# A change to a kernel

A Trainium2 kernel in raw Bass. Each change is traced through the code before it is run; then its result is given, and at the end why.

## The inputs

From the reference program:

~~~python
D_MODEL = 1024
BATCH = 1
SEQ = 256
DEPTH = 2
N_META = 16
BLOCK = 128
PAD = BLOCK - N_META
ROPE_THETA = 10000.0
NORM_EPS = 1e-6
MASK_VALUE = -1e30
MLA_HEADS = 8
MLA_Q_LORA = 256
MLA_KV_LORA = 128
MLA_NOPE = 64
MLA_ROPE = 32
MLA_V = 64
MLA_QK = MLA_NOPE + MLA_ROPE
SB_HEADS = 8
SB_HEAD_DIM = 64
DIFF_HEADS = 4
DIFF_HEAD_DIM = 64
DIFF_V_DIM = 2 * DIFF_HEAD_DIM
N_BRANCHES = 3
MLA_OUT = MLA_HEADS * MLA_V
SB_OUT = SB_HEADS * SB_HEAD_DIM
DIFF_QK = DIFF_HEADS * 2 * DIFF_HEAD_DIM
DIFF_OUT = DIFF_HEADS * DIFF_V_DIM
BRANCH_WIDTH = MLA_OUT + SB_OUT + DIFF_OUT
D_FF = 4 * D_MODEL
IN_SIZES = (MLA_Q_LORA, MLA_KV_LORA, MLA_ROPE,
            SB_OUT, SB_OUT, SB_OUT,
            DIFF_QK, DIFF_QK, DIFF_OUT,
            N_BRANCHES * D_MODEL)
IN_COLS = sum(IN_SIZES)
MOBA_HEAD_DIM = 128
MOBA_HEADS = D_MODEL // (2 * MOBA_HEAD_DIM)
MOBA_BLOCK = 256
MOBA_TOPK = 3
MOBA_QBLOCK = 32
GLA_DV = 128
GLA_HEADS = D_MODEL // (2 * GLA_DV)
GLA_DK = GLA_DV // 2
def setup_inputs(seed=0):
    out = dict(first_inputs(seed))
    for name, value in second_inputs(seed + 1).items():
        if name != "x":
            out[name + "_2"] = value
    return out
def setup_inputs(seed=0):
    import zlib
    import numpy as np
    out = dict(_drawn_inputs(seed))
    spreads = {}
    factors = {'mla_cq_norm_g': 8.0,
     'mla_ckv_norm_g': 6.136,
     'mla_q_norm_g': 8.0,
     'mla_k_norm_g': 7.693,
     'diff_q_norm_g': 3.447,
     'diff_k_norm_g': 3.57,
     'diff_out_norm_g': 3.11,
     'gate_b': 6.011,
     'rpe_bias_2': 10.772,
     'ev_gk_b_2': 8.0,
     'ev_norm_2': 27.923,
     'od_a_log_2': 3.989,
     'od_norm_2': 34.313}
    for name, (base, spread) in spreads.items():
        noise = np.random.default_rng([zlib.crc32(name.encode()), seed]).standard_normal(out[name].shape)
        drawn = base * np.exp(spread * noise) if base else spread * noise
        out[name] = __import__('jax').numpy.asarray(drawn.astype(out[name].dtype))
    for name, factor in factors.items():
        out[name] = (out[name] * factor).astype(out[name].dtype)
    return out
~~~

## The kernel

This version passes the check below. Parts that the changes do not touch are left out, as marked.

~~~python
import math
from contextlib import contextmanager
import numpy as np
import concourse.bass as bass
from concourse import mybir
F32 = mybir.dt.float32
ALU = mybir.AluOpType
ACT = mybir.ActivationFunctionType
AX = mybir.AxisListType.X
P = 128
D = 1024
DC = D // P
SEQ = 256
META = 16
T = META + SEQ
DEPTH = 2
# ... lines 17 to 26 left out
NE, TOPK, NG = 64, 6, 8
ROUTED_SCALE = 2.5
ALPHA = float((2 * DEPTH) ** 0.25)
# ... lines 30 to 32 left out
CAP = 64
NOV = SEQ * TOPK // (CAP + 1) + 1
NENT = NE + NOV
STATIC = 6
OUTSIDE = 512
# ... lines 38 to 49 left out
def shape_constants():
# ... lines 51 to 81 left out
    gk = np.ones((P, SEQ))
# ... lines 83 to 85 left out
    j = np.arange(SEQ)
    oh[rpe_bucket(SEQ - 1 - j), j] = 1
    c["bucket_rev"] = oh
    c["before"] = i[:, None] < i[None]
    c["iota"] = np.broadcast_to(np.arange(SEQ)[None], (P, SEQ))
    c["token"] = np.arange(P)[:, None] + np.array([[0, P]]) - OUTSIDE
# ... lines 92 to 99 left out
CONST_W = [("ident", P), ("ones", P), ("causal_add", SW), ("strict_neg", SW), ("strict_add", SW), ("scan_keep", SW),
           ("mla_cos", 48), ("mla_sin", 48), ("df_cos", 96), ("df_sin", 96), ("mb_add", 384), ("cum", P),
           ("chunk_ones", P), ("strictT", P), ("levelT", 6 * P), ("gla_causalT", CH), ("gla_keep", SEQ),
           ("bucket_rev", 512), ("before", P), ("iota", SEQ), ("token", 2), ("entry", NOV)]
# ... lines 104 to 111 left out
def dense_parts():
# ... lines 113 to 115 left out
    for L in range(DEPTH):
# ... lines 117 to 137 left out
class Done:
    def __init__(self, nc, name, known):
        self.sem, self.n, self.known = nc.alloc_semaphore(name), 0, known.get(name, {})
        self.at, self.turns, self.loop = {}, {}, None
    def up(self, instruction, *what):
        instruction.then_inc(self.sem, 1)
        self.n += 1
        if what:
            self.at[what] = self.n
        return self.n
    def mark(self, *what):
        self.at[what] = self.n
    def of(self, *what):
        return self.known.get(what, 1)
    def so_far(self):
        if self.loop is None:
            return self.n
        what, i = self.loop
        return self.n + self.turns_of(*what) * i
    def turns_of(self, *what):
        return self.known.get(("turns",) + what, 1)
# ... lines 159 to 174 left out
def build(nc, io, out_ap, known):
    te, ve, ac, po, sp = nc.tensor, nc.vector, nc.scalar, nc.gpsimd, nc.sync
# ... lines 177 to 179 left out
    RTR, GKW, RPE = sb("RTR", [P, DEPTH, DC, NE], F32), sb("GKW", [16, 256], F32), sb("RPE", [32, 4], F32)
    NTI = sb("NTI", [P, DEPTH], mybir.dt.int32)
    EIDI = sb("EIDI", [P, DEPTH, 4 + NOV], mybir.dt.int32)
    LAM = sb("LAM", [P, 8], F32)
    X, H = sb("X", [P, DC, T], F32), sb("H", [P, DC, T], F32)
    MODS = sb("MODS", [P, 6 + DEPTH * 48], F32)
    MOD = MODS[:, 6:].rearrange("p (l c) -> p l c", l=DEPTH)
# ... lines 187 to 192 left out
    first_loads, later_loads = nc.alloc_semaphore("first_loads"), nc.alloc_semaphore("later_loads")
    dense = Ring(WD, 4, [nc.alloc_semaphore(f"dense_landed{s}") for s in range(4)])
    experts = [Ring(WM, 6, [nc.alloc_semaphore(f"expert_landed{s}_{L}") for s in range(6)]) for L in range(DEPTH)]
    tails = [[nc.alloc_semaphore(f"tail_landed{s}_{L}") for s in (1, 2)] for L in range(DEPTH)]
    ADA = 3
    ada_landed = [nc.alloc_semaphore(f"ada_landed{s}") for s in range(ADA)]
    skew_stored, skew_loaded = nc.alloc_semaphore("skew_stored"), nc.alloc_semaphore("skew_loaded")
    stored = nc.alloc_semaphore("stored")
    EPOCHS = DEPTH + 1
# ... lines 202 to 230 left out
    S = SEQ
# ... lines 232 to 243 left out
    SVT = flat(wm_flat[:, 8 * T:], 1536, 3, 8)
    A2 = A1 + 8 * T + 1536
    DQ, DK, DV = area(A2, 3, 8, 64), area(A2 + 1536, 3, 8, 64), area(A2 + 3072, 3, 4, 128)
    DQT, DKT = area(A2 + 4608, 4, T), area(A2 + 4608 + 4 * T, 4, T)
    ROPE_D = WM[:, ADA + 1:ADA + 3].rearrange("p s w -> p (s w)")
    A3 = A0 + 4800
    GATES = [flat(wm_flat[:, 2 * WSLOT:2 * WSLOT + 12 * T], 12 * T, 12), area(A3, 12, T)]
    MG, TM = area(A3 + 12 * T, DC, T), area(A3 + 20 * T, T)
    def gates(c, n=1):
        return GATES[c // 12][:, c % 12:c % 12 + n, :]
    BESIDE_MLA, BESIDE_SB, BESIDE_DF = (2, 1, 1, 2, 1, 1, 2, 1, 1), (4, 4, 4, 4, 4, 5, 5, 6, 6), (2, 1, 1, 1, 1)
    def in_turn(*order):
        for steps, n in order:
            for _ in range(n):
                yield next(steps, None)
    def beside_sb(dq, dk, dv, rope_dq, rope_dk, gate, dqt, dkt):
        yield from in_turn((dq, 6), (dk, 6), (rope_dq, 1), (gate, 1), (dv, 1), (gate, 1), (rope_dq, 1), (dv, 1), (gate, 1),
                           (dv, 1), (rope_dq, 1), (gate, 1), (dv, 1), (rope_dk, 1), (gate, 1), (rope_dk, 1), (dv, 1), (gate, 1),
                           (dv, 1), (rope_dk, 1), (gate, 2), (dqt, 4), (gate, 2), (dkt, 4))
    F, RL = area(0, 32, T), area(32 * T, 8, T)
    SQF = area(0, DC, T)
    WA = [WORK[:, SW * j:SW * (j + 1)] for j in range(8)]
    PT0 = [WORK[:, 8 * SW + j * 656:8 * SW + j * 656 + T] for j in range(2)]
    PT1 = [WORK[:, 8 * SW + j * 656 + T:8 * SW + (j + 1) * 656] for j in range(2)]
    E_MIX, E_MQ, E_MK, E_MV = area(0, DC, S), area(2048, 4, S), area(3072, 4, S), area(4096, 2, 512)
    E_GQ, E_GK, E_GV, E_GG = area(5120, 2, S), area(5632, 2, S), area(6144, 2, 512), area(7168, 4, S)
    E_GL, E_RB, E_RPB, E_BIAS = area(8192, S), area(8448, 4, 512), area(10496, 4, P), area(11008, 4, 384)
    E_PB = [area(12544 + 384 * j, 384) for j in range(2)]
    E_PT = [area(13312 + 384 * j, 384) for j in range(2)]
    E_LG, E_BC, E_KE, E_QE, E_KN = [area(14080 + 512 * j, 2, S) for j in range(5)]
    E_DL, E_KNT, E_OG = area(16640, 2, 4), area(16648, 2, S), area(17160, 4, S)
    E_ATM, E_STA = area(18184, 4, 2, CH), area(18696, 2, P)
    skew = nc.dram_tensor("skew", (P, 4, 512), F32, kind="Internal").ap()
    O_MIX, O_GATE, O_KV, O_QC = area(0, DC, S), area(2048, 8, S), area(4096, 16, S), area(8192, 8, S)
    O_BA, O_BETA, O_GD, O_SP, O_EA = (area(10240, 2, 16), area(10272, 2, 8), area(10288, 2, 8), area(10304, 2, 8),
                                     area(10320, 8))
    O_STATE, O_SMALL = area(10328, 8, P), area(11352, 2, 32)
    O_KEEP = 11416
    O_RAW = [area(O_KEEP + j * (S + 3), S + 3) for j in range(2)]
    h_flat = H.rearrange("p a b -> p (a b)")
    def tiles_of(a, n):
        return [a[:, DC * P * j:DC * P * (j + 1)].rearrange("p (a b) -> p a b", a=DC) for j in range(n)]
    O_BUF = [tiles_of(AR[:, O_KEEP:O_KEEP + 8 * DC * P], 8) + tiles_of(h_flat, 2), tiles_of(wm_flat, 10)]
    LN_SQ = area(0, DC, S)
    def odd_tiles(t):
        GB, BB, RW, KBG, VB, KEND, TI, TT, AM, XX = O_BUF[t]
        return AM, VB, XX, TT, RW, KEND, GB
    class At:
        def __init__(self):
            self.at = 0
        def get(self, *dims):
            self.at += int(np.prod(dims))
            return area(self.at - int(np.prod(dims)), *dims)
    ar = At()
    M_SC, M_SE, M_WT = ar.get(2, NE), ar.get(2, 72), ar.get(2, NE)
    M_G8, M_GS, M_GM = ar.get(2, 8, 8), ar.get(2, 12), ar.get(2, 8)
    M_M8, M_RP, M_Y = ar.get(2, 8), ar.get(2, 72), ar.get(2, D)
    M_RK, M_WA = ar.get(2, NENT + 4), ar.get(2, NENT // 2 + 2, 3)
    M_SEL, M_CNT, M_XE = ar.get(2, NE), ar.get(NE), ar.get(NE)
    M_FROM, M_ONES = ar.get(NE), ar.get(NE)
    M_NT, M_EVEN = ar.get(2), ar.get(NOV // 2)
    M_HT, M_EX, M_XG, M_XT = ar.get(2, D), ar.get(2, 2, S), ar.get(DC, P), ar.get(D)
    M_PM, M_PWT, M_IW = ar.get(2, 2, CAP), ar.get(2, P), ar.get(NENT // 2 + 2, 3)
    M_IX = sb("IX", [P, 2], mybir.dt.uint32)
# ... lines 308 to 313 stand in the diff
    M_T1, M_FP, M_RP1, M_EID = ar.get(NOV, NE), ar.get(NE), ar.get(2, NE), ar.get(4 + NOV)
    B_GU, B_X, B_D = 4, 5, (6, 7)
    def weights(L, e):
        return [io["experts"][L, e, which] for which in range(3)]
    def weights_at(L, e):
        return [io["experts"][L, bass.ds(e, 1), which].rearrange("o p w -> (o p) w") for which in range(3)]
    @contextmanager
    def repeat(engine, done, n, *what):
        before = done.n
        with engine.Fori(0, n) as i:
            done.loop = what, i
            yield i
            done.loop = None
        done.turns[what] = done.n - before
        if isinstance(n, int):
            done.n = before + n * done.turns[what]
    def tensor_program():
        PE, VE, AC = PES[0], VES[0], ACS[0]
        owed, turn, held = [[] for _ in range(8)], [0], []
        uses = [0]
        def reader(j):
            return (VE, AC)[j % 2]
        def mm(out, lhsT, rhs, start=True, stop=True):
            return te.matmul(out, lhsT, rhs, start=start, stop=stop, skip_group_check=True)
        def transposed(out, src):
            n = src.shape[0]
            return te.matmul(out, src, ident[0:n, 0:n], start=True, stop=True, is_transpose=True, skip_group_check=True)
        def bank(what, *readers):
            while turn[0] % 8 in held:
                turn[0] += 1
            b = turn[0] % 8
            turn[0] += 1
            for done, label in owed[b]:
                te.wait_ge(done.sem, done.of(*label))
            owed[b] = [(done, what) for done in readers]
            assert what not in bank_of, what
            bank_of[what] = b
            return PS[:, b, :]
        def take(k, w):
            n = uses[0]
            uses[0] += 1
            te.wait_ge(*dense.landed(n))
            return dense.slot(n, k, w)
        def used(n=None):
            dense_at[uses[0] - 1 if n is None else n] = (PES.index(PE), PE.n)
        def sum_k(out, lhs, rhs, more=True):
            for j, (a, b) in enumerate(zip(lhs, rhs)):
                m = mm(out, a, b, start=j == 0, stop=j == len(lhs) - 1)
            return m
        def column_sums(what, src, width):
            o = bank(what, AC)
            PE.up(sum_k(o[:, 0:width], [ones] * len(src), src), *what)
        def feature_steps(what, src, kc, width, n_slots, readers):
            for s in range(n_slots):
                n, slot = uses[0], take(kc, 256)
                for j in range(2):
                    label = what + (2 * s + j,)
                    o = bank(label, readers(2 * s + j))
                    PE.up(sum_k(o[:, 0:width], [slot[:, k, j * P:(j + 1) * P] for k in range(kc)],
                                [src[:, k, 0:width] for k in range(kc)]), *label)
                    if j == 1:
                        used(n)
                    yield
        def token_steps(what, src, kc, tiles, n_slots, readers, step=256):
            for s in range(n_slots):
                use, slot = uses[0], take(kc, step)
                for t, (t0, n) in enumerate(tiles):
                    label = what + (s, t)
                    o = bank(label, readers(t))
                    PE.up(sum_k(o[0:n, 0:step], [src[:, k, t0:t0 + n] for k in range(kc)],
                                [slot[:, k, :] for k in range(kc)]), *label)
# ... lines 385 to 418 left out
        def first_layer(L):
            lo = META if L == DEPTH - 1 else 0
# ... lines 421 to 550 left out
            for b in range(8):
                for done, label in owed[b]:
                    te.wait_ge(done.sem, done.of(*label))
                owed[b] = []
            n0 = uses[0]
            per = VE.turns_of("ff1", L)
# ... lines 557 to 569 left out
            for i in range(4):
                for s in range(4):
                    dense_at[n0 + 4 * i + s] = (0, PE.at[("ff1 used", L, s)] + i * PE.turns[("ff1", L)])
            uses[0] += 16
            n0 = uses[0]
            per = VE.turns_of("ff2", L)
# ... lines 576 to 588 left out
            for i in range(4):
                for s in range(4):
                    dense_at[n0 + 4 * i + s] = (0, PE.at[("ff2 used", L, s)] + i * PE.turns[("ff2", L)])
# ... lines 592 to 699 left out
        def odd_mixer():
# ... lines 701 to 716 left out
            def by_head(what, t, lhs, rhs, readers):
                for q in range(2):
                    label = (what, t, q)
                    o = bank(label, readers(q))
                    for h in range(4):
                        m = mm(o[:, h * P:(h + 1) * P], lhs(4 * q + h), rhs(4 * q + h))
                    PE.up(m, *label)
# ... lines 724 to 798 left out
        def moe_layer(L):
# ... lines 800 to 825 left out
            for bk in (4, 5):
                for done, label in owed[bk]:
                    te.wait_ge(done.sem, done.of(*label))
# ... lines 829 to 833 left out
            for b in range(8):
                for done, label in owed[b]:
                    te.wait_ge(done.sem, done.of(*label))
                owed[b] = []
            def numbers(p, *label):
                for t in range(2):
                    m = mm(PS[:, B_D[1], 0:3], M_PM[:, t], M_WA[:, t, bass.ds(p, 1), :], start=t == 0, stop=t == 1)
                PE.up(m, *label)
            te.wait_ge(VE.sem, VE.of("chosen 0", L))
            numbers(0, "numbers 0", L)
# ... lines 844 to 879 left out
                def of(j, k, w):
                    te.wait_ge(*ring.landed(first + j))
                    return ring.slot(first + j, k, w)
                return of
            def landed_in(first, i):
                def of(j, k, w):
                    sem, count = ring.landed(first + j)
                    te.wait_ge(sem, count + 16 * i)
                    return ring.slot(first + j, k, w)
                return of
            def pair(what, p, slots, landings, before, at):
# ... lines 891 to 893 left out
                if before:
                    te.wait_ge(AC.sem, at(AC, what + ("turned before",)))
                    te.wait_ge(VE.sem, at(VE, what + ("numbers before",)))
                    down(lambda j, k, w: slots(4 + j, k, w), what + ("d",))
                te.wait_ge(tokens_landed[L], landings)
# ... lines 899 to 907 left out
                numbers(p + 2, *what, "numbers")
# ... lines 909 to 913 left out
            numbers(1, "numbers 1", L)
            te.wait_ge(tokens_landed[L], 16)
# ... lines 916 to 918 left out
            static = lambda done, label: done.of(*label)
            pair(("pair", L, 0), 0, landed(3), 32, False, static)
            for p in range(1, STATIC):
                pair(("pair", L, p), p, landed(7 + 6 * (p - 1)), 16 * (p + 2), True, static)
            n0 = 7 + 6 * (STATIC - 1)
            with repeat(te, PE, NE // 2 - 1 - STATIC, "pairs", L) as i:
                pair(("pairs", L), i + STATIC, landed_in(n0, i), 16 * (STATIC + 2) + 16 * i, True,
                     lambda done, label: done.of(*label) + done.turns_of("pairs", L) * i)
            PE.mark("before more", L)
            turns = te.value_load(NTI[0:1, L:L + 1], min_val=1, max_val=1 + NOV // 2)
            with repeat(te, PE, turns, "more", L) as i:
                pair(("more", L), i + (NE // 2 - 1), landed_in(n0 + 6 * (NE // 2 - 1 - STATIC), i), 16 * (NE // 2 + 1) + 16 * i, True,
                     lambda done, label: done.of(*label) + done.turns_of("more", L) * i)
            te.wait_ge(VE.sem, VE.of("before more", L) + VE.turns_of("more", L) * turns)
            te.wait_ge(AC.sem, AC.of("before more", L) + AC.turns_of("more", L) * turns)
            return turns
        def moe_end(L, turns):
# ... lines 936 to 947 left out
            te.wait_ge(tokens_landed[L], 16 * (NE // 2 + 1) + 16 * turns)
# ... lines 949 to 967 left out
        for L in range(DEPTH):
            first_layer(L)
        te.wait_ge(VE.sem, VE.of("ff2 ends", DEPTH - 1))
# ... lines 971 to 974 left out
        turns = moe_layer(0)
        PE, VE, AC = PES[1], VES[1], ACS[1]
        moe_end(0, turns)
        odd_mixer()
        turns = moe_layer(1)
        PE, VE, AC = PES[2], VES[2], ACS[2]
        moe_end(1, turns)
    def vector_program():
        PE, VE, AC = PES[0], VES[0], ACS[0]
# ... lines 984 to 1045 left out
        def attended(what, pair, dst):
            ve.wait_ge(PE.sem, PE.of(*what, "out"))
            VE.up(ve.tensor_copy(dst, ps(*pair)[:, 0:T]), *pair)
# ... lines 1049 to 1058 left out
        def first_layer(L):
            lo = META if L == DEPTH - 1 else 0
# ... lines 1061 to 1206 left out
            with repeat(ve, VE, 4, "ff1", L) as i:
                for b in range(8):
                    ve.wait_ge(AC.sem, AC.of("ff1 relu", L, b) + AC.turns_of("ff1", L) * i)
                    f, r = F[:, bass.ds(i * 8 + b, 1), lo:T], RL[:, b:b + 1, lo:T]
                    VE.up(ve.tensor_tensor(f, r, r, ALU.mult), "ff1 squared", L, b)
                    if b == 2:
                        ve.wait_ge(PE.sem, PE.of("ff1 ada sums", L) + PE.turns_of("ff1", L) * i)
                        VE.up(ada_out(PS[:, b, T:T + 6], bass.ds(i * 6 + 48 * L, 6)))
# ... lines 1215 to 1219 left out
            with repeat(ve, VE, 4, "ff2", L) as i:
                ve.wait_ge(PE.sem, PE.of("ff2 ada sums", L) + PE.turns_of("ff2", L) * i)
                VE.up(ada_out(PS[:, 2, 0:6], bass.ds(i * 6 + 48 * L + 24, 6)))
# ... lines 1223 to 1225 left out
                ve.wait_ge(PE.sem, PE.of("ff2 used", L, 3) + PE.turns_of("ff2", L) * i)
                for j in range(2):
                    x = X[:, bass.ds(i * 2 + j, 1), lo:T]
# ... lines 1229 to 1498 left out
        def moe_layer(L):
# ... lines 1500 to 1513 left out
            VE.up(ve.memset(M_SE[:, :, NE:NE + 2], 3e38))
            own()
            for t in range(2):
                VE.up(ve.max(M_M8[:, t, :], M_GS[:, t, :]))
                own()
                VE.up(ve.match_replace(M_RP[:, t, 0:12], M_M8[:, t, :], M_GS[:, t, :], -3e38))
            own()
            VE.up(ve.tensor_scalar(M_GM, M_RP[:, :, 0:8], -2e38, BIG, ALU.is_gt, ALU.mult))
            own()
            se = M_SE[:, :, 0:NE].rearrange("p t (g e) -> p t g e", g=NG)
            VE.up(ve.tensor_tensor(se, se, M_GM.unsqueeze(3).broadcast_to([P, 2, NG, 8]), ALU.subtract))
            own()
            for t in range(2):
                VE.up(ve.max(M_M8[:, t, :], M_SE[:, t, :]))
                own()
                VE.up(ve.match_replace(M_RP[:, t, :], M_M8[:, t, :], M_SE[:, t, :], -3e38))
            own()
            VE.up(ve.tensor_scalar(M_WT, M_RP[:, :, 0:NE], -2e38, None, ALU.is_lt))
            VE.up(ve.tensor_scalar(M_SEL, M_RP[:, :, 0:NE], -2e38, None, ALU.is_lt), "sel", L)
            own()
            VE.up(ve.tensor_tensor(M_WT, M_WT, M_SC, ALU.mult))
            sm = M_M8[:, :, 0:1]
            own()
            VE.up(ve.tensor_reduce(sm, M_WT, AX, ALU.add))
            own()
            VE.up(ve.tensor_scalar(sm, sm, 1e-20, None, ALU.add))
            own()
            VE.up(ve.reciprocal(sm, sm))
            own()
            VE.up(ve.tensor_scalar(sm, sm, ROUTED_SCALE, None, ALU.mult))
            own()
            VE.up(ve.tensor_tensor(M_WT, M_WT, sm.broadcast_to([P, 2, NE]), ALU.mult))
            VE.up(ve.memset(M_RK, -1.0))
            VE.up(ve.memset(M_WA, 0.0))
            own()
            for t in range(2):
                VE.up(ve.tensor_copy(M_WA[:, t, 0:NE // 2, 1:3], M_WT[:, t].rearrange("p (a b) -> p a b", b=2)))
                VE.up(ve.tensor_copy(M_WA[:, t, :, 0], cst("token")[:, t:t + 1].broadcast_to([P, NENT // 2 + 2])))
            ve.wait_ge(PE.sem, PE.of("ranks", L))
            rk = M_RK[:, :, 0:NE]
            VE.up(ve.scalar_tensor_tensor(rk, ps("ranks", L)[:, 0:2 * NE].rearrange("p (t e) -> p t e", t=2), 1.0, M_SEL, ALU.add, ALU.mult))
            own()
            VE.up(ve.tensor_scalar(rk, rk, -1.0, None, ALU.add))
            VE.up(ve.tensor_copy(M_CNT, ps("ranks", L)[:, 2 * NE:3 * NE]), "ranks", L)
            VE.up(ve.memset(M_ONES, 1.0))
            VE.up(ve.tensor_scalar(M_NUM, cst("iota"), -float(OUTSIDE), None, ALU.add))
            own()
            VE.up(ve.tensor_scalar(M_XE, M_CNT, float(CAP), None, ALU.is_gt))
            for q in (2, 3):
                VE.up(ve.tensor_scalar(M_FROM, M_CNT, float(q * CAP), None, ALU.is_gt))
                own()
                VE.up(ve.tensor_tensor(M_XE, M_XE, M_FROM, ALU.add))
                own()
            VE.up(ve.tensor_tensor_scan(M_FROM, M_ONES, M_XE, 0.0, ALU.mult, ALU.add))
            own()
            VE.up(ve.tensor_scalar(M_EVEN, cst("entry")[:, 0:NOV:2], M_FROM[:, NE - 1:NE], None, ALU.is_lt))
            own()
            VE.up(ve.tensor_reduce(M_NT[:, 0:1], M_EVEN, AX, ALU.add))
            own()
            VE.up(ve.tensor_scalar(M_NT[:, 1:2], M_NT[:, 0:1], 1.0, None, ALU.add))
            own()
            VE.up(ve.tensor_copy(NTI[:, L:L + 1], M_NT[:, 1:2]), "turns", L)
            for t in range(2):
                copy(("ht", L, t, 0), M_HT[:, t, 0:512], ps("ht", L, t, 0))
# ... lines 1578 to 1587 stand in the diff
            up = PS[:, 5, :].rearrange("p (f s) -> p f s", f=2)
            ve.wait_ge(AC.sem, AC.of("shared sigmoid", L))
            VE.up(ve.tensor_tensor(ex, ex, gp, ALU.mult))
            own()
# ... lines 1592 to 1601 stand in the diff
            def entries():
                VE.up(ve.tensor_tensor(M_FP, M_FROM, M_XE, ALU.subtract))
                VE.up(ve.tensor_scalar(M_RP1, rk, 1.0, None, ALU.add))
                VE.up(ve.tensor_tensor(M_MEM, jb, M_FROM.unsqueeze(1).broadcast_to(grid), ALU.is_lt))
                own()
                VE.up(ve.tensor_tensor(M_T1, jb, M_FP.unsqueeze(1).broadcast_to(grid), ALU.is_lt))
                own()
                VE.up(ve.tensor_tensor(M_MEM, M_MEM, M_T1, ALU.subtract))
                own()
                yield
                def of_entry(out, values):
                    VE.up(ve.tensor_tensor(M_T1, M_MEM, values.unsqueeze(1).broadcast_to(grid), ALU.mult))
                    own()
                    sums = M_T1 if len(out.shape) == 2 else M_T1.rearrange("p (a b) e -> p a b e", b=2)
                    VE.up(ve.tensor_reduce(out, sums, AX, ALU.add))
                    own()
                of_entry(M_ENT, M_FP)
                VE.up(ve.tensor_tensor(M_ENT, M_ENT, ent, ALU.subtract))
                own()
                VE.up(ve.tensor_scalar(M_ENT, M_ENT, -1.0, float(CAP), ALU.add, ALU.mult))
                yield
                for t in range(2):
                    more = M_RK[:, t, NE:NENT]
                    of_entry(more, M_RP1[:, t])
                    VE.up(ve.tensor_tensor(more, more, M_ENT, ALU.add))
                    own()
                    VE.up(ve.tensor_scalar(more, more, -1.0, None, ALU.add))
                    of_entry(M_WA[:, t, NE // 2:NENT // 2, 1:3], M_WT[:, t])
                    yield
                of_entry(M_EID[:, 4:4 + NOV], cst("iota")[:, 0:NE])
                for j in range(4):
                    VE.up(ve.memset(M_EID[:, j:j + 1], float(NE - 4 + j)))
                own()
                VE.up(ve.tensor_copy(EIDI[:, L, :], M_EID), "entries", L)
            def weights_turned(p):
                for q in range(2):
                    half = slice(CAP * q, CAP * q + CAP)
                    VE.up(ve.tensor_scalar(M_PWT[half].rearrange("p t s -> p (t s)"), M_NUM[half], M_IW[half, bass.ds(p, 1), 0],
                                           M_IW[half, bass.ds(p, 1), 1 + q], ALU.is_equal, ALU.mult))
            def pair(what, p, before, at):
                VE.at[what + ("numbers before",)] = VE.n
                if before:
                    ve.wait_ge(PE.sem, at(PE, what + ("added before",)))
                    weights_turned(p - 1)
                choose(p + 2, *what, "chosen")
                ve.wait_ge(AC.sem, at(AC, what + ("sigmoid",)))
                VE.up(ve.tensor_tensor(M_HM, M_HM, PS[:, B_GU, 0:256], ALU.mult))
                own()
                VE.up(ve.tensor_tensor(M_HM, M_HM, PS[:, B_GU, 256:512], ALU.mult), *what, "hidden")
                if before:
                    for q in range(2):
# ... lines 1653 to 1659 stand in the diff
            for p in range(STATIC):
                pair(("pair", L, p), p, p > 0, static)
                own()
                advance(more_entries, 1)
            run(more_entries)
            own()
            with repeat(ve, VE, NE // 2 - 1 - STATIC, "pairs", L) as i:
                pair(("pairs", L), i + STATIC, True, lambda done, label: done.of(*label) + done.turns_of("pairs", L) * i)
            VE.mark("before more", L)
            turns = ve.value_load(NTI[0:1, L:L + 1], min_val=1, max_val=1 + NOV // 2)
            with repeat(ve, VE, turns, "more", L) as i:
                pair(("more", L), i + (NE // 2 - 1), True, lambda done, label: done.of(*label) + done.turns_of("more", L) * i)
            ve.wait_ge(PE.sem, PE.of("before more", L) + PE.turns_of("more", L) * turns)
            ve.wait_ge(AC.sem, AC.of("before more", L) + AC.turns_of("more", L) * turns)
            return lambda: weights_turned(turns + (NE // 2 - 2))
        def moe_end(L, last_weights):
            last_weights()
            VE.mark("last weights", L)
            for q in range(2):
                ve.wait_ge(PE.sem, PE.of("last down", L, q))
                VE.up(ve.tensor_copy(M_YE[:, q, :], PS[:, B_D[q], :]), "last ye", L, q)
            ve.wait_ge(PE.sem, PE.of("summed", L, 1))
            for t in range(2):
                VE.up(ve.tensor_copy(M_Y[:, t, 0:512], PS[:, 2 * t, :]), "y", L, 2 * t)
            for c in range(DC):
                VE.up(ve.tensor_scalar(X2[:, c, :], X2[:, c, :], ALPHA, None, ALU.mult))
            own()
            for c in range(DC):
                ve.wait_ge(PE.sem, PE.of("yt", L, c))
                VE.up(ve.scalar_tensor_tensor(X2[:, c, :], ps("yt", L, c)[:, 0:S], MOD[:, L, 40 + c:41 + c], X2[:, c, :], ALU.mult, ALU.add),
                      "yt", L, c)
            own()
            layer_norm(("ffn ln", L), lambda c: col("ln_ffn_g_2", 8 * L + c), lambda c: col("ln_ffn_b_2", 8 * L + c))
        ve.wait_ge(first_loads, 64)
        VE.up(ve.memset(EPSC[:, 0:1], EPS))
        VE.up(ve.memset(EPSC[:, 1:2], LN_EPS))
        VE.up(ve.memset(EPSC[:, 2:3], 1.0))
        VE.up(ve.memset(EPSC[:, 3:4], 0.0), "eps")
        ve.wait_ge(AC.sem, AC.of("c sigmoid"))
        c_in = COLS[:, COL_AT["c_2"][0]:COL_AT["c_2"][0] + DC]
        VE.up(ve.tensor_tensor(CA[:], CA[:], c_in, ALU.mult))
        VE.up(ve.memset(ACC, 0.0), "acc zeroed")
        own()
        for L in range(DEPTH):
            first_layer(L)
        ve.wait_ge(PE.sem, PE.of("last ada sums"))
        VE.up(ada_out(PS[:, 0, 0:6], slice(96, 102)))
        own()
        for L in range(DEPTH):
            for q in (1, 4):
                VE.up(ve.tensor_scalar(MOD[:, L, 8 * q:8 * q + 8], MOD[:, L, 8 * q:8 * q + 8], 1.0, None, ALU.add))
        ve.wait_ge(later_loads, 64)
        x_moved = AR[:, 0:DC * S].rearrange("p (a b) -> p a b", a=DC)
        VE.up(ve.tensor_copy(x_moved, X[:, :, META:T]))
        own()
        VE.up(ve.tensor_copy(X2, x_moved), "modulations")
        own()
        even_mixer()
        last_weights = moe_layer(0)
        PE, VE, AC = PES[1], VES[1], ACS[1]
        moe_end(0, last_weights)
        odd_mixer()
        last_weights = moe_layer(1)
        PE, VE, AC = PES[2], VES[2], ACS[2]
        moe_end(1, last_weights)
        VE.mark("finished")
    def scalar_program():
        PE, VE, AC = PES[0], VES[0], ACS[0]
# ... lines 1728 to 1756 left out
        def norm_rope(what, TMt, d, work, L, between=iter(())):
# ... lines 1758 to 1779 left out
        def first_layer(L):
            lo = META if L == DEPTH - 1 else 0
# ... lines 1782 to 1886 left out
            per = VE.turns_of("ff1", L)
            with repeat(ac, AC, 4, "ff1", L) as i:
                for b in range(8):
                    ac.wait_ge(PE.sem, PE.of("ff1", L, b) + PE.turns_of("ff1", L) * i)
# ... lines 1891 to 2029 left out
        def moe_layer(L):
# ... lines 2031 to 2036 left out
            def x_half(half, label, count):
                ac.wait_ge(PE.sem, count)
                AC.up(act(M_XG[:, 4 * half:4 * half + 4, :], PS[:, B_X, :].rearrange("p (c s) -> p c s", c=4), Copy), *label)
            x_half(0, ("first x0", L), PE.of("first x0", L))
            x_half(1, ("first x1", L), PE.of("first x1", L))
            def pair(what, at):
                AC.at[what + ("x1 read before",)] = AC.n - (0 if what == ("pair", L, 0) else 1)
# ... lines 2044 to 2050 left out
            static = lambda done, label: done.of(*label)
            for p in range(STATIC):
                pair(("pair", L, p), static)
            with repeat(ac, AC, NE // 2 - 1 - STATIC, "pairs", L) as i:
                pair(("pairs", L), lambda done, label: done.of(*label) + done.turns_of("pairs", L) * i)
            AC.mark("before more", L)
            ac.wait_ge(VE.sem, VE.of("turns", L))
            turns = ac.value_load(NTI[0:1, L:L + 1], min_val=1, max_val=1 + NOV // 2)
            with repeat(ac, AC, turns, "more", L) as i:
                pair(("more", L), lambda done, label: done.of(*label) + done.turns_of("more", L) * i)
            ac.wait_ge(PE.sem, PE.of("before more", L) + PE.turns_of("more", L) * turns)
            ac.wait_ge(VE.sem, VE.of("before more", L) + VE.turns_of("more", L) * turns)
        def moe_end(L):
            ac.wait_ge(PE.sem, PE.of("summed", L, 1))
            for t in range(2):
                AC.up(act(M_Y[:, t, 512:1024], PS[:, 2 * t + 1, :], Copy), "y", L, 2 * t + 1)
            ac.preload_act_table_set("natural_log_exp_and_others")
            layer_norm(("ffn ln", L))
        cut = CONST_AT["mb_add"][0]
        ac.dma_start(X[:], io["xT"]).then_inc(first_loads, 16)
        ac.dma_start(COLS[:], io["cols"]).then_inc(first_loads, 16)
        ac.dma_start(CST[:, 0:cut], io["const"][:, 0:cut]).then_inc(first_loads, 16)
        ac.dma_start(ROWS[:], io["rows"].partition_broadcast(P)).then_inc(first_loads, 16)
        ac.dma_start(CST[:, cut:], io["const"][:, cut:]).then_inc(later_loads, 16)
        ac.dma_start(RTR[:], io["moe_router_w_2"].rearrange("l (c p) e -> p l c e", p=P)).then_inc(later_loads, 16)
        ac.dma_start(GKW[:], io["ev_gk_w2_2"][0]).then_inc(later_loads, 16)
        ac.dma_start(RPE[:], io["rpe_bias_2"]).then_inc(later_loads, 16)
        ac.wait_ge(first_loads, 64)
        ac.wait_ge(VE.sem, VE.of("eps"))
        c_at = COL_AT["c_2"][0]
        AC.up(act(CA[:], COLS[:, c_at:c_at + DC], Sigmoid), "c sigmoid")
        ac.preload_act_table_set("natural_log_exp_and_others")
        for L in range(DEPTH):
            first_layer(L)
        ac.wait_ge(later_loads, 64)
        even_mixer()
        moe_layer(0)
        PE, VE, AC = PES[1], VES[1], ACS[1]
        moe_end(0)
        odd_mixer()
        moe_layer(1)
        PE, VE, AC = PES[2], VES[2], ACS[2]
        moe_end(1)
        ac.wait_ge(VE.sem, VE.of("finished"))
        ac.dma_start(out_ap, X2).then_inc(stored, 16)
        ac.wait_ge(stored, 16)
    def gpsimd_program():
        PE, VE, AC = PES[0], VES[0], ACS[0]
        for L in range(DEPTH):
            if L:
                po.wait_ge(VE.sem, VE.of("ff2 ends", L - 1))
            POS.up(po.memset(QTM, 0.0))
            POS.up(po.memset(KTM, 0.0), "mla zeroed", L)
            po.wait_ge(PE.sem, PE.of("mla", L, MLA_H - 1, "out"))
            po.wait_ge(VE.sem, VE.of("attended a", L))
            POS.up(po.memset(DQ, 0.0))
            POS.up(po.memset(DK, 0.0), "diff zeroed", L)
        po.wait_ge(VE.sem, VE.of("even rb", 2))
        po.wait_ge(AC.sem, AC.of("even rb", 3))
        po.dma_start(skew, E_RB).then_inc(skew_stored, 16)
        po.wait_ge(skew_stored, 16)
        for h in range(4):
            for o, n, c0 in ((255, P, 0), (127, 2 * P, P)):
                src = bass.AP(tensor=skew.tensor, offset=512 * h + o, ap=[[4 * 512 - 1, P], [1, n]])
                po.dma_start(E_BIAS[:, h, c0:c0 + n], src).then_inc(skew_loaded, 16)
        def moe_layer(L):
            PE, VE, AC = PES[L], VES[L], ACS[L]
            for t in range(2):
                po.wait_ge(VE.sem, VE.of("ht", L, t, 0))
                po.wait_ge(AC.sem, AC.of("ht", L, t, 1))
                po.dma_start(tokens[L][t * P:(t + 1) * P], M_HT[:, t, :]).then_inc(tokens_stored[L], 16)
            POS.up(po.memset(M_XT, 0.0), "tokens zeroed", L)
            po.wait_ge(POS.sem, POS.of("tokens zeroed", L))
            po.wait_ge(tokens_stored[L], 32)
# ... lines 2125 to 2147 stand in the diff
        loads = [0]
        def load(count):
            for n in range(loads[0], loads[0] + count):
                if n >= dense.depth:
                    epoch, use = dense_at.get(n - dense.depth, (0, 1))
                    sp.wait_ge(PES[epoch].sem, use)
                rows, columns = DENSE[n][3], DENSE[n][5]
                size = rows // P * columns
                sp.dma_start(WD[:, n % dense.depth, 0:size], io["dense"][n, :, 0:size]).then_inc(dense.ready[n % dense.depth], 16)
            loads[0] += count
        def ada_load(L, i, first):
            for s in range(ADA):
                sp.dma_start(WM[:, s], io["ada"][L, 3 * (first + i) + s]).then_inc(ada_landed[s], 16)
        def first_layer(L):
            VE = VES[0]
            load(38)
            for i in range(4):
                load(4)
                if i == 0:
                    sp.wait_ge(VE.sem, VE.of("h2", L))
                else:
                    sp.wait_ge(VE.sem, VE.of("ff1 ada", L) + VE.turns_of("ff1", L) * (i - 1))
                ada_load(L, i, 0)
            for i in range(4):
                load(4)
                if i == 0:
                    sp.wait_ge(VE.sem, VE.of("ff1 ends", L))
                else:
                    sp.wait_ge(VE.sem, VE.of("ff2 ada", L) + VE.turns_of("ff2", L) * (i - 1))
                ada_load(L, i, 4)
        def even_mixer():
            load(17)
        def odd_mixer():
            load(21)
        def moe_layer(L):
            PE, VE = PES[L], VES[L]
            ring = experts[L]
            def fill(n, src):
                sem, _ = ring.landed(n)
                sp.dma_start(WM[:, n % ring.depth], src).then_inc(sem, 16)
            def used(label, count=0):
                sp.wait_ge(PE.sem, PE.of(*label) + count)
            for n in range(3):
                fill(n, io["shared"][L, n])
            e = [weights(L, j) for j in range(4)]
            fill(3, e[0][0])
            fill(4, e[1][0])
            fill(5, e[0][1])
            used(("shared gate up", L, 4))
            fill(6, e[1][1])
            used(("shared gate up", L, 5))
            fill(7, e[2][0])
            used(("shared down", L))
            fill(8, e[3][0])
            used(("pair", L, 0, "gu", 0))
            fill(9, e[2][1])
            fill(10, e[3][1])
            used(("pair", L, 0, "gu", 1))
            fill(11, e[0][2])
            fill(12, e[1][2])
            def turn(n, of, after):
                after(("gu", 0))
                fill(n, of(0, 0))
# ... lines 2211 to 2217 left out
            for p in range(2, STATIC):
                gates = [weights(L, 2 * p + q) for q in range(2)]
                downs = [weights(L, 2 * p - 2 + q) for q in range(2)]
                turn(1 + 6 * p, lambda which, q: (downs if which == 2 else gates)[q][which], lambda label: used(("pair", L, p - 1) + label))
            per = PE.turns_of("pairs", L)
            n0 = 1 + 6 * STATIC
            with sp.Fori(0, NE // 2 - 1 - STATIC) as i:
                gates = [weights_at(L, i * 2 + (2 * STATIC + q)) for q in range(2)]
                downs = [weights_at(L, i * 2 + (2 * STATIC - 2 + q)) for q in range(2)]
                turn(n0, lambda which, q: (downs if which == 2 else gates)[q][which],
                     lambda label: sp.wait_ge(PE.sem, PE.of("pair", L, STATIC - 1, *label) + per * i))
            sp.wait_ge(VE.sem, VE.of("entries", L))
            turns = sp.value_load(NTI[0:1, L:L + 1], min_val=1, max_val=1 + NOV // 2)
            def entry(at):
                return sp.value_load(EIDI[0:1, L, bass.ds(at, 1)], min_val=0, max_val=NE - 1)
            with sp.Fori(0, turns) as i:
                gates = [weights_at(L, entry(i * 2 + (2 + q))) for q in range(2)]
                downs = [weights_at(L, entry(i * 2 + q)) for q in range(2)]
                turn(n0, lambda which, q: (downs if which == 2 else gates)[q][which],
                     lambda label: sp.wait_ge(PE.sem, PE.of("more", L, *label) - per + per * i))
            sp.wait_ge(PE.sem, PE.of("more", L, "gu", 0) - per + per * turns)
            for q in range(2):
                sp.dma_start(WM[:, 1 + q],
                             weights_at(L, entry(turns * 2 + q))[2]).then_inc(tails[L][q], 16)
        for L in range(DEPTH):
# ... lines 2243 to 2256 left out
    counts = {done.sem.name: {**done.at, **{("turns",) + what: n for what, n in done.turns.items()}}
# ... lines 2258 to 2262 left out
def kernel(**inputs):
# ... lines 2264 to 2274 left out
    arrays["ada"] = np.stack([[slot_of(get["ada_w_2"][L][:, 256 * s:256 * s + 256]) for s in range(24)] for L in range(DEPTH)])
    arrays["shared"] = np.stack([[slot_of(get[f"sh_w_{n}_2"][L]) for n in ("gate", "up", "down")] for L in range(DEPTH)])
    arrays["experts"] = np.stack([[[slot_of(get[f"moe_w_{n}_2"][L, e]) for n in ("gate", "up", "down")] for e in range(NE)]
                                  for L in range(DEPTH)])
    for n in ("rpe_bias_2", "ev_gk_w2_2", "moe_router_w_2"):
        arrays[n] = np.ascontiguousarray(get[n])
    def program(known):
# ... lines 2282 to 2284 left out
        out = nc.dram_tensor("out_xT", (P, DC, SEQ), F32, kind="ExternalOutput").ap()
# ... lines 2286 to 2290 left out
    return np.ascontiguousarray(y.transpose(2, 1, 0).reshape(1, SEQ, D))
~~~

## The check

Each version is built for the chip and then run in the instruction-level simulator with its race detector on. The run must end, and the outputs must be finite and agree with the reference within bounds. A version can fail by a data race, a semaphore race, a deadlock, NaN or inf, wrong values, a read of memory that it has not written, or a refusal by the build. The simulator fills memory that was never written with NaN and refuses most reads of bytes that still belong to an earlier tile.

## Change 1, to the kernel above

~~~diff
--- before.py
+++ after.py
@@ -308,6 +308,8 @@
     M_NUM = ar.get(SEQ)
     tokens = [nc.dram_tensor(f"tokens{L}", (SEQ, D), F32, kind="Internal").ap() for L in range(DEPTH)]
     tokens_stored = [nc.alloc_semaphore(f"tokens_stored{L}") for L in range(DEPTH)]
+    numbered = [nc.alloc_semaphore(f"numbered{L}") for L in range(DEPTH)]
+    first_numbered = [nc.alloc_semaphore(f"first_numbered{L}") for L in range(DEPTH)]
     tokens_landed = [nc.alloc_semaphore(f"tokens_landed{L}") for L in range(DEPTH)]
     M_HB, M_YE, M_HM = ar.get(2, P), ar.get(2, 512), ar.get(256)
     M_MEM, M_ENT = ar.get(NOV, NE), ar.get(NOV)
@@ -1578,10 +1580,10 @@
             def choose(p, *label):
                 VE.up(ve.tensor_tensor(M_PM, cst("iota")[:, 0:CAP].unsqueeze(1).unsqueeze(1).broadcast_to([P, 2, 2, CAP]),
                                        M_RK[:, :, bass.ds(p * 2, 2)].unsqueeze(3).broadcast_to([P, 2, 2, CAP]), ALU.is_equal), *label)
-            def numbers(p, column, *label):
+            def numbers(p, column, made, *label):
                 o = PS[:, B_D[1], 0:3]
-                VE.up(ve.tensor_copy(M_IW[:, bass.ds(p, 1), :], o))
-                VE.up(ve.tensor_scalar(M_IX[:, column:column + 1], o[:, 0:1], float(OUTSIDE), float(SEQ - 1), ALU.add, ALU.min), *label)
+                ve.tensor_scalar(M_IX[:, column:column + 1], o[:, 0:1], float(OUTSIDE), float(SEQ - 1), ALU.add, ALU.min).then_inc(made, 1)
+                VE.up(ve.tensor_copy(M_IW[:, bass.ds(p, 1), :], o), *label)
             choose(0, "chosen 0", L)
             ex, hb = M_EX[:, 0], M_EX[:, 1]
             gp = PS[:, 4, :].rearrange("p (f s) -> p f s", f=2)
@@ -1592,10 +1594,10 @@
             ve.wait_ge(PE.sem, PE.of("shared gate up", L, 5))
             VE.up(ve.tensor_tensor(hb, ex, up, ALU.mult), "shared hidden", L)
             ve.wait_ge(PE.sem, PE.of("numbers 0", L))
-            numbers(0, 0, "numbers 0", L)
+            numbers(0, 0, first_numbered[L], "numbers 0", L)
             choose(1, "chosen 1", L)
             ve.wait_ge(PE.sem, PE.of("numbers 1", L))
-            numbers(1, 1, "numbers 1", L)
+            numbers(1, 1, first_numbered[L], "numbers 1", L)
             ent = cst("entry")
             grid = [P, NOV, NE]
             jb = ent.unsqueeze(2).broadcast_to(grid)
@@ -1653,7 +1655,7 @@
                         ve.wait_ge(PE.sem, at(PE, what + ("d", q)))
                         VE.up(ve.tensor_copy(M_YE[:, q, :], PS[:, B_D[q], :]), *what, "ye", q)
                 ve.wait_ge(PE.sem, at(PE, what + ("numbers",)))
-                numbers(p + 2, 0, *what, "numbers")
+                numbers(p + 2, 0, numbered[L], *what, "numbers")
             static = lambda done, label: done.of(*label)
             own()
             more_entries = entries()
@@ -2125,23 +2127,22 @@
             def fetch(column):
                 po.indirect_dma_start(M_XT, None, tokens[L],
                                       bass.IndirectOffsetOnAxis(M_IX[:, column:column + 1], 0)).then_inc(tokens_landed[L], 16)
-            po.wait_ge(VE.sem, VE.of("numbers 0", L))
+            def numbers_made():
+                po.wait_ge(numbered[L], 1)
+                po.sem_clear(numbered[L])
+            po.wait_ge(first_numbered[L], 1)
             fetch(0)
-            po.wait_ge(VE.sem, VE.of("numbers 1", L))
+            po.wait_ge(first_numbered[L], 2)
             po.wait_ge(PE.sem, PE.of("first x1", L))
             fetch(1)
-            for p in range(STATIC):
-                po.wait_ge(VE.sem, VE.of("pair", L, p, "numbers"))
-                fetch(0)
-            with po.Fori(0, NE // 2 - 1 - STATIC) as i:
-                po.wait_ge(VE.sem, VE.of("pairs", L, "numbers") + VE.turns_of("pairs", L) * i)
+            with po.Fori(0, NE // 2 - 1) as i:
+                numbers_made()
                 fetch(0)
             po.wait_ge(VE.sem, VE.of("turns", L))
             turns = po.value_load(NTI[0:1, L:L + 1], min_val=1, max_val=1 + NOV // 2)
             with po.Fori(0, turns) as i:
-                po.wait_ge(VE.sem, VE.of("more", L, "numbers") + VE.turns_of("more", L) * i)
+                numbers_made()
                 fetch(0)
-            po.wait_ge(tokens_landed[L], 16 * (NE // 2 + 1) + 16 * turns)
         for L in range(DEPTH):
             moe_layer(L)
     def sync_program():
~~~

### Trace

1. Hunks in order.
 - Hunk 1: four new semaphores, `numbered0/1` and `first_numbered0/1`.
 - Hunk 2: `numbers` on Vector now writes `M_IX` first and increments `made`. It then copies PSUM bank 7 columns 0:3 into `M_IW` and increments `VE.sem`. The `VE.sem` count per call goes from 2 to 1.
 - Hunk 3: the two initial calls use `first_numbered[L]`.
 - Hunk 4: the pair calls use `numbered[L]`.
 - Hunk 5: Pool waits on the new semaphores and clears `numbered[L]` after each wait. The static six trips and the 25 loop trips merge into one `Fori(0, 31)`. The final `tokens_landed` wait goes.

2. Names and space. `numbered` and `first_numbered` are allocated in the scope of `build`, before either program uses them. Printed allocations (4 dense, 12 expert, 4 tail, 3 ada, a few single ones, the epoch sets) are a few dozen against the 256 on the core, of which some are reserved. No SBUF is added.

3. Operands. `tensor_scalar` still reads `o[:, 0:1]` from PSUM into `M_IX`, one PSUM input, and the copy is unchanged too. Only their order and the attached increments differ. Neither reads what the other writes, so no `own()` is needed between them.

4. Counts of `numbered[L]`. NE//2 is 32. Vector increments once in each of the STATIC = 6 pairs, once in each of the 32-1-6 = 25 "pairs" trips, and `turns` times in "more": 31 + turns. Pool consumes `NE // 2 - 1` = 31, then `turns`. Equal. Fetches total 2 + 31 + turns = 33 + turns. PE's `moe_end` waits for `16 * (NE // 2 + 1) + 16 * turns`, which is the same number.

5. Can Vector increment `numbered` a second time before Pool clears the first?
 - Pair 0: PE waits `tokens_landed` 32, does `numbers(2)`, and Vector waits for it and increments `numbered` to 1. Pool passes, clears to 0, then issues fetch(0).
 - Pair 1: PE waits `16 * (p + 2)` = 48 before its `numbers(p + 2, ...)`. 48 needs the fetch that Pool issued after the clear. Vector's next increment waits on `PE.of(..., "numbers")`.
 - Chain: clear, DMA issue, DMA completion, PE wait, matmul, Vector wait, increment. The clear and the DMA trigger stand in order in Pool's instruction stream. The semaphore therefore never holds 2.

6. Middle and last trips. Static p = 5 waits 112; "pairs" i = 0 waits 16*8 = 128; i = 24 waits 128 + 384 = 512. "more" i = 0 waits 16*33 = 528, which is 33 fetches: 2 initial plus 31. At i = turns-1 PE waits 528 + 16*(turns-1), again one fetch behind Vector's next increment. The lockstep also holds across the boundary between Pool's loops; an increment made while Pool loads `turns` stays at 1 until it is consumed.

7. Is the initial wait ambiguous? `first_numbered[L]` is never cleared. Pool waits 1, then 2; the increments come from two Vector instructions in FIFO order. A value already at 2 still satisfies "at least 1" with the first increment included. Each layer has its own semaphore, so nothing stale carries over from layer 0.

8. Does clearing collide with other users of `numbered`? Its only printed waiter is Pool itself, and its only incrementer is Vector. The increment before each clear has been observed by the wait at 1 directly in front. Step 5 orders the next one.

9. `M_IX` column 0 is reused each pair. The indirect DMA reads it; Vector rewrites it only after PE has seen that DMA's full 16. Initially both fetches share `tokens_landed`, but `fetch(1)` waits for PE's "first x1", and PE waits 16 before its "first" work. Only one fetch is in flight, so 32 cannot be met early. Column 0's first rewrite comes after 32.

10. `M_XT` is single. Each fetch overwrites what PE read in the pair. The increment of `numbered` still comes after Vector's wait on PE's "numbers" of that pair, as `VE.sem` did. PE's token reads lie in lines left out; what the fetch knows of PE is unchanged by the hunk.

11. Bank 7 readers. `M_IX`'s instruction no longer increments `VE.sem`, so is its read covered when PE writes bank 7 next? PE's `down` waits `"numbers before"`, which is `VE.n` at the pair's start and so includes the copy. The copy follows the `M_IX` instruction on Vector, whose queue the Trainium skill calls strict FIFO on the PSUM page. The copy's completion increment comes behind the earlier read. PE's own groups rely on one increment on the last of several instructions too, though that is another engine.

12. The converse: Pool may now proceed before the bank 7 copy ends. Could PE overwrite bank 7 in that gap? For pairs with `before`, `down` waits for "numbers before", which covers the copy. In pair 0 there is no such wait; PE's `numbers(2)` uses `M_PM` made by "chosen". Its wait is in lines 899 to 907, not printed. Vector does give `choose(p + 2, *what, "chosen")` a label, later in FIFO order than the "numbers 1" copy. The same reasoning concerns `numbers(1)` and "chosen 1", issued after the "numbers 0" copy; PE's `"chosen 0"` wait is printed for the first call. No printed line shows a write escaping.

13. `M_IW` is read by `weights_turned(p - 1)`. Row p-1 was written in pair p-3 or before. Every pair has an `own()` between its two `M_HM` products, after that write. For p = 1 and 2, rows 0 and 1 come before the `own()` that precedes the static loop. Closed.

14. Count bookkeeping. `VE.at`, `turns` and `done.n` are measured from `VE.up`, and consumers use `of` and `turns_of`. One fewer increment per call shifts all of them alike. Pool no longer uses `VE.of(..., "numbers")`, and `*label` still marks the copy.

15. Removed final wait. Pool's next accesses are layer 1's `tokens` DMA and the `M_XT` memset. Both follow `VE.of("ht", 1, t, 0)`. PE waits for all 33 + turns fetches in `moe_end(0)` before "yt", Vector waits for "yt", and layer 1's "ht" comes after that. For layer 1, the output store waits for Vector "finished", behind the same PE wait. Nothing is left in flight.

16. Weighing. No fault follows from the printed lines. The riskiest access is `po.sem_clear(numbered[L])` against Vector's next increment, closed by `te.wait_ge(tokens_landed[L], landings)` ahead of PE's `numbers(p + 2, ...)`. Next comes the uncounted bank 7 read, closed by Vector's FIFO order. The remaining risk is how the race detector treats a clear, or pair 0's unprinted wait. The forecast is a pass.

Verdict before the run: it passes the check (chance of passing: 80 in 100).

### Result

The version passed the check. It also gave the right result on a Trainium2 chip.

## Why change 1 passed

A near version failed with a semaphore race:

~~~text
SemaphoreRace: DVE (I-9046) increments semaphore 140:numbered0 from 0 to 1 but is not ordered after Pool (I-12009), which cleared it: on hardware the increment may land before that and be discarded.
~~~

From that version to this one:

~~~diff
--- before.py
+++ after.py
@@ -310,4 +310,5 @@
     tokens_stored = [nc.alloc_semaphore(f"tokens_stored{L}") for L in range(DEPTH)]
     numbered = [nc.alloc_semaphore(f"numbered{L}") for L in range(DEPTH)]
+    first_numbered = [nc.alloc_semaphore(f"first_numbered{L}") for L in range(DEPTH)]
     tokens_landed = [nc.alloc_semaphore(f"tokens_landed{L}") for L in range(DEPTH)]
     M_HB, M_YE, M_HM = ar.get(2, P), ar.get(2, 512), ar.get(256)
@@ -1580,7 +1581,7 @@
                 VE.up(ve.tensor_tensor(M_PM, cst("iota")[:, 0:CAP].unsqueeze(1).unsqueeze(1).broadcast_to([P, 2, 2, CAP]),
                                        M_RK[:, :, bass.ds(p * 2, 2)].unsqueeze(3).broadcast_to([P, 2, 2, CAP]), ALU.is_equal), *label)
-            def numbers(p, column, *label):
+            def numbers(p, column, made, *label):
                 o = PS[:, B_D[1], 0:3]
-                ve.tensor_scalar(M_IX[:, column:column + 1], o[:, 0:1], float(OUTSIDE), float(SEQ - 1), ALU.add, ALU.min).then_inc(numbered[L], 1)
+                ve.tensor_scalar(M_IX[:, column:column + 1], o[:, 0:1], float(OUTSIDE), float(SEQ - 1), ALU.add, ALU.min).then_inc(made, 1)
                 VE.up(ve.tensor_copy(M_IW[:, bass.ds(p, 1), :], o), *label)
             choose(0, "chosen 0", L)
@@ -1594,8 +1595,8 @@
             VE.up(ve.tensor_tensor(hb, ex, up, ALU.mult), "shared hidden", L)
             ve.wait_ge(PE.sem, PE.of("numbers 0", L))
-            numbers(0, 0, "numbers 0", L)
+            numbers(0, 0, first_numbered[L], "numbers 0", L)
             choose(1, "chosen 1", L)
             ve.wait_ge(PE.sem, PE.of("numbers 1", L))
-            numbers(1, 1, "numbers 1", L)
+            numbers(1, 1, first_numbered[L], "numbers 1", L)
             ent = cst("entry")
             grid = [P, NOV, NE]
@@ -1655,5 +1656,5 @@
                         VE.up(ve.tensor_copy(M_YE[:, q, :], PS[:, B_D[q], :]), *what, "ye", q)
                 ve.wait_ge(PE.sem, at(PE, what + ("numbers",)))
-                numbers(p + 2, 0, *what, "numbers")
+                numbers(p + 2, 0, numbered[L], *what, "numbers")
             static = lambda done, label: done.of(*label)
             own()
@@ -2130,7 +2131,7 @@
                 po.wait_ge(numbered[L], 1)
                 po.sem_clear(numbered[L])
-            numbers_made()
+            po.wait_ge(first_numbered[L], 1)
             fetch(0)
-            numbers_made()
+            po.wait_ge(first_numbered[L], 2)
             po.wait_ge(PE.sem, PE.of("first x1", L))
             fetch(1)
~~~

A clear is safe only if the next increment is ordered after it; the message states this rule. The riskiest place is `po.sem_clear(numbered[L])` against Vector's next pair increment. PE's `te.wait_ge(tokens_landed[L], landings)` closes it. Pair 0 waits for 32, so both initial fetches must land. Pair 1 waits for 48, so it needs the fetch that Pool issued after its first clear. Only then does PE run `numbers(p + 2, *what, "numbers")`, which Vector waits for before it increments.

The two initial calls lack that chain. PE issues `numbers(1, "numbers 1", L)` before `te.wait_ge(tokens_landed[L], 16)`, and Vector's second call waits only for PE's "numbers 1". In the near version both calls incremented `numbered[L]`, and Pool cleared after each. The message, an increment of `numbered0` from 0 to 1 not ordered after Pool's clear, most likely names the second call against the first clear, though it prints only ids. On hardware the increment may be discarded, by the message; Pool would then wait at its second `numbers_made()` (chip not run).

This version counts the initial calls on `first_numbered[L]`, which is never cleared, with waits for 1 and 2. The first clear of `numbered[L]` follows pair 0's increment, and the 48 wait protects the next one.

The trace in hindsight. The forecast was right. Step 5 decided it, with landings 32 and 48 around the clear, and step 7 covered the initial calls through "is never cleared". It did not say that those two calls lack the landing wait, which is why this version gives them their own semaphore. The recount agrees: 6 + 25 = 31 increments before "more", 33 + turns fetches, and waits of 112, 128, 512 and 528. Step 2's semaphore total was an estimate. Steps 9, 10, 12 and 15 leaned partly on left-out PE lines. The pass settles for the checker the doubts about the clear and pair 0's bank 7 write; the correct chip run shows no harm there but proves no ordering.

To carry over. When a counted wait becomes wait-then-clear on a reused semaphore, trace for every increment, the start-up ones included, a chain from the previous clear to it. Start-up calls issued ahead of the loop's feedback wait may have none.
